# Moving the forget-gate log-sigmoid of the prologue into a tokens-on-partitions layout, with PE transposes there and back through the TURNED bank

A Trainium2 kernel in raw Bass, reviewed for correctness before it was run.

## The reference

~~~python
import jax, jax.numpy as jnp
from jax import lax
import numpy as np
D_MODEL = 2048
BATCH = 1
SEQ = 256
DEPTH = 1
DEC_BATCH = 1
DEC_SEQ = 64
PAST_LEN = 128
CHUNK = 64
N_PAST_CHUNKS = 8
A_REACH = N_PAST_CHUNKS * CHUNK
HEAD_DIM = 128
H_A = 8
H_B = 8
W_A = H_A * HEAD_DIM
W_B = H_B * HEAD_DIM
REL_CLIP = 128
N_REL = 2 * REL_CLIP + 1
D_FF = 4 * D_MODEL
D_PLE = 256
Q_BLOCK = 128
RMS_EPS = 1e-6
D_IN = 3 * W_A + 3 * W_B + H_B + 2 * D_MODEL
SPLITS = [int(s) for s in np.cumsum([W_A, W_A, W_A, W_B, W_B, W_B, H_B, D_MODEL])]
SCALE = HEAD_DIM ** -0.5
NEG = -1e30
kernel_name = 'hybrid_chunkband_fox_stream_step'
def rmsnorm(x, g):
    x32 = x.astype(jnp.float32)
    y = x32 * lax.rsqrt(jnp.mean(x32 * x32, axis=-1, keepdims=True) + RMS_EPS)
    return (y * g.astype(jnp.float32)).astype(x.dtype)
def heads(t, h):
    return t.reshape(t.shape[:-1] + (h, HEAD_DIM))
def mix_inputs(h, g_mix, w_in, b_f):
    n = rmsnorm(h, g_mix)
    u = n @ w_in
    qa, ka, va, qb, kb, vb, fl, ga, gb = jnp.split(u, SPLITS, axis=-1)
    logf = jax.nn.log_sigmoid(fl.astype(jnp.float32) + b_f.astype(jnp.float32))
    return (heads(qa, H_A), heads(ka, H_A), heads(va, H_A),
            heads(qb, H_B), heads(kb, H_B), heads(vb, H_B), logf, ga, gb)
def rel_bias_lookup(table, dist):
    idx = np.clip(dist, -REL_CLIP, REL_CLIP) + REL_CLIP
    return jnp.take(table.astype(jnp.float32), jnp.asarray(idx), axis=1)
def band_attn_prompt(q, k, v, table):
    b, s, h, d = q.shape
    nc = s // CHUNK
    n_off = N_PAST_CHUNKS + 1
    qc = q.reshape(b, nc, CHUNK, h, d)
    pad = jnp.zeros((b, A_REACH, h, d), k.dtype)
    kp = jnp.concatenate([pad, k], axis=1).reshape(b, nc + N_PAST_CHUNKS, CHUNK, h, d)
    vp = jnp.concatenate([pad.astype(v.dtype), v], axis=1).reshape(b, nc + N_PAST_CHUNKS, CHUNK, h, d)
    scores = jnp.concatenate(
        [jnp.einsum('bcihd,bcjhd->bhcij', qc, kp[:, j:j + nc]) for j in range(n_off)],
        axis=-1).astype(jnp.float32) * SCALE
    kk = np.arange(n_off * CHUNK)
    k_chunk = kk // CHUNK - N_PAST_CHUNKS
    k_pos = k_chunk * CHUNK + kk % CHUNK
    q_pos = np.arange(CHUNK)
    bias = rel_bias_lookup(table, q_pos[:, None] - k_pos[None, :])
    valid = (np.arange(nc)[:, None] + k_chunk[None, :]) >= 0
    scores = jnp.where(valid[None, None, :, None, :], scores + bias[:, None], NEG)
    probs = jax.nn.softmax(scores, axis=-1).astype(v.dtype)
    out = sum(jnp.einsum('bhcij,bcjhd->bcihd', probs[..., j * CHUNK:(j + 1) * CHUNK], vp[:, j:j + nc])
              for j in range(n_off))
    return out.reshape(b, s, h, d)
def band_attn_sample(q, k_new, v_new, k_cache, v_cache, table):
    t = q.shape[1]
    L = k_cache.shape[1]
    k = jnp.concatenate([k_cache.astype(k_new.dtype), k_new], axis=1)
    v = jnp.concatenate([v_cache.astype(v_new.dtype), v_new], axis=1)
    scores = jnp.einsum('bqhd,bkhd->bhqk', q, k).astype(jnp.float32) * SCALE
    k_pos = np.concatenate([np.arange(L) - L, np.arange(t)])
    bias = rel_bias_lookup(table, np.arange(t)[:, None] - k_pos[None, :])
    probs = jax.nn.softmax(scores + bias[None], axis=-1).astype(v.dtype)
    out = jnp.einsum('bhqk,bkhd->bqhd', probs, v)
    return out, k[:, -L:], v[:, -L:]
def fox_prompt(q, k, v, logf):
    b, s, h, d = q.shape
    nb = s // Q_BLOCK
    Fk = jnp.cumsum(logf, axis=1).transpose(0, 2, 1)
    qb = q.reshape(b, nb, Q_BLOCK, h, d).transpose(1, 0, 2, 3, 4)
    Fq = Fk.reshape(b, h, nb, Q_BLOCK).transpose(2, 0, 1, 3)
    qpos = jnp.arange(s).reshape(nb, Q_BLOCK)
    kpos = jnp.arange(s)
    def block(args):
        qi, fqi, pi = args
        sc = (jnp.einsum('bqhd,bkhd->bhqk', qi, k).astype(jnp.float32) * SCALE
              + (fqi[..., None] - Fk[:, :, None, :]))
        sc = jnp.where(pi[:, None] >= kpos[None, :], sc, NEG)
        p = jax.nn.softmax(sc, axis=-1).astype(v.dtype)
        return jnp.einsum('bhqk,bkhd->bqhd', p, v)
    out = lax.map(block, (qb, Fq, qpos))
    return out.transpose(1, 0, 2, 3, 4).reshape(b, s, h, d)
def fox_sample(q, k_new, v_new, lf_new, k_cache, v_cache, lf_cache):
    t = q.shape[1]
    L = k_cache.shape[1]
    k = jnp.concatenate([k_cache.astype(k_new.dtype), k_new], axis=1)
    v = jnp.concatenate([v_cache.astype(v_new.dtype), v_new], axis=1)
    lf = jnp.concatenate([lf_cache.astype(jnp.float32), lf_new], axis=1)
    F = jnp.cumsum(lf, axis=1).transpose(0, 2, 1)
    sc = (jnp.einsum('bqhd,bkhd->bhqk', q, k).astype(jnp.float32) * SCALE
          + (F[:, :, L:, None] - F[:, :, None, :]))
    mask = (L + np.arange(t))[:, None] >= np.arange(L + t)[None, :]
    sc = jnp.where(mask[None, None], sc, NEG)
    p = jax.nn.softmax(sc, axis=-1).astype(v.dtype)
    return jnp.einsum('bhqk,bkhd->bqhd', p, v)
def finish_layer(h, oa, ob, ga, gb, ple, w_a_proj, w_b_proj, w_o, g_mlp, w_up, w_down,
                 g_ple, w_ple_gate, w_ple_proj):
    ya = oa.reshape(oa.shape[:2] + (W_A,)) @ w_a_proj
    yb = ob.reshape(ob.shape[:2] + (W_B,)) @ w_b_proj
    m = jax.nn.sigmoid(ga) * ya + jax.nn.sigmoid(gb) * yb
    h = h + m @ w_o
    a = rmsnorm(h, g_mlp) @ w_up
    h = h + jnp.square(jax.nn.relu(a)) @ w_down
    gate = jax.nn.sigmoid(rmsnorm(h, g_ple) @ w_ple_gate)
    return h + (ple.astype(h.dtype) @ w_ple_proj) * gate
def setup_inputs(seed: int = 0) -> dict:
    key = jax.random.key(seed)
    ks = jax.random.split(key, 32)
    f32 = jnp.float32
    la = min(A_REACH, PAST_LEN)
    def nrm(k, shape, scale=1.0):
        return jax.random.normal(k, shape, f32) * scale
    def gain(k, shape):
        return 1.0 + 0.05 * jax.random.normal(k, shape, f32)
    return {
        'x_prompt': nrm(ks[0], (BATCH, SEQ, D_MODEL)),
        'x_sample': nrm(ks[1], (DEC_BATCH, DEC_SEQ, D_MODEL)),
        'p_prompt': nrm(ks[2], (DEPTH, BATCH, SEQ, D_PLE)),
        'p_sample': nrm(ks[3], (DEPTH, DEC_BATCH, DEC_SEQ, D_PLE)),
        'cache_a_k': nrm(ks[4], (DEPTH, DEC_BATCH, la, H_A, HEAD_DIM)),
        'cache_a_v': nrm(ks[5], (DEPTH, DEC_BATCH, la, H_A, HEAD_DIM)),
        'cache_b_k': nrm(ks[6], (DEPTH, DEC_BATCH, PAST_LEN, H_B, HEAD_DIM)),
        'cache_b_v': nrm(ks[7], (DEPTH, DEC_BATCH, PAST_LEN, H_B, HEAD_DIM)),
        'cache_b_logf': jax.nn.log_sigmoid(3.0 + nrm(ks[8], (DEPTH, DEC_BATCH, PAST_LEN, H_B))),
        'g_mix': gain(ks[9], (DEPTH, D_MODEL)),
        'w_in': nrm(ks[10], (DEPTH, D_MODEL, D_IN), D_MODEL ** -0.5),
        'b_f': 3.0 + 0.5 * jax.random.normal(ks[11], (DEPTH, H_B), f32),
        'rel_bias': nrm(ks[12], (DEPTH, H_A, N_REL), 0.1),
        'w_a_proj': nrm(ks[13], (DEPTH, W_A, D_MODEL), W_A ** -0.5),
        'w_b_proj': nrm(ks[14], (DEPTH, W_B, D_MODEL), W_B ** -0.5),
        'w_o': nrm(ks[15], (DEPTH, D_MODEL, D_MODEL), D_MODEL ** -0.5),
        'g_mlp': gain(ks[16], (DEPTH, D_MODEL)),
        'w_up': nrm(ks[17], (DEPTH, D_MODEL, D_FF), D_MODEL ** -0.5),
        'w_down': nrm(ks[18], (DEPTH, D_FF, D_MODEL), D_FF ** -0.5),
        'g_ple': gain(ks[19], (DEPTH, D_MODEL)),
        'w_ple_gate': nrm(ks[20], (DEPTH, D_MODEL, D_MODEL), D_MODEL ** -0.5),
        'w_ple_proj': nrm(ks[21], (DEPTH, D_PLE, D_MODEL), D_PLE ** -0.5),
        'g_final': gain(ks[22], (D_MODEL,)),
    }
def reference(x_prompt, x_sample, p_prompt, p_sample, cache_a_k, cache_a_v, cache_b_k,
              cache_b_v, cache_b_logf, g_mix, w_in, b_f, rel_bias, w_a_proj, w_b_proj, w_o,
              g_mlp, w_up, w_down, g_ple, w_ple_gate, w_ple_proj, g_final):
    sa_kp, sa_vp, sb_kp, sb_vp, sb_lp = [], [], [], [], []
    sa_ks, sa_vs, sb_ks, sb_vs, sb_ls = [], [], [], [], []
    hp, hs = x_prompt, x_sample
    for i in range(DEPTH):
        qa, ka, va, qb, kb, vb, lf, ga, gb = mix_inputs(hp, g_mix[i], w_in[i], b_f[i])
        oa = band_attn_prompt(qa, ka, va, rel_bias[i])
        ob = fox_prompt(qb, kb, vb, lf)
        la = min(A_REACH, hp.shape[1])
        sa_kp.append(ka[:, -la:])
        sa_vp.append(va[:, -la:])
        sb_kp.append(kb)
        sb_vp.append(vb)
        sb_lp.append(lf)
        hp = finish_layer(hp, oa, ob, ga, gb, p_prompt[i], w_a_proj[i], w_b_proj[i], w_o[i],
                          g_mlp[i], w_up[i], w_down[i], g_ple[i], w_ple_gate[i], w_ple_proj[i])
        qa, ka, va, qb, kb, vb, lf, ga, gb = mix_inputs(hs, g_mix[i], w_in[i], b_f[i])
        oa, nka, nva = band_attn_sample(qa, ka, va, cache_a_k[i], cache_a_v[i], rel_bias[i])
        ob = fox_sample(qb, kb, vb, lf, cache_b_k[i], cache_b_v[i], cache_b_logf[i])
        sa_ks.append(nka)
        sa_vs.append(nva)
        sb_ks.append(kb)
        sb_vs.append(vb)
        sb_ls.append(lf)
        hs = finish_layer(hs, oa, ob, ga, gb, p_sample[i], w_a_proj[i], w_b_proj[i], w_o[i],
                          g_mlp[i], w_up[i], w_down[i], g_ple[i], w_ple_gate[i], w_ple_proj[i])
    y_prompt = rmsnorm(hp, g_final)
    y_sample = rmsnorm(hs, g_final)
    return (y_prompt, y_sample,
            jnp.stack(sa_kp), jnp.stack(sa_vp), jnp.stack(sb_kp), jnp.stack(sb_vp), jnp.stack(sb_lp),
            jnp.stack(sa_ks), jnp.stack(sa_vs), jnp.stack(sb_ks), jnp.stack(sb_vs), jnp.stack(sb_ls))
_drawn_inputs = setup_inputs
def setup_inputs(seed=0):
    import zlib
    import numpy as np
    out = dict(_drawn_inputs(seed))
    spreads = {}
    factors = {'cache_b_logf': 20.643, 'rel_bias': 7.67, 'g_ple': 22.38}
    for name, (base, spread) in spreads.items():
        noise = np.random.default_rng([zlib.crc32(name.encode()), seed]).standard_normal(out[name].shape)
        drawn = base * np.exp(spread * noise) if base else spread * noise
        out[name] = __import__('jax').numpy.asarray(drawn.astype(out[name].dtype))
    for name, factor in factors.items():
        out[name] = (out[name] * factor).astype(out[name].dtype)
    return out
~~~

## The kernel before

This version passed the check below.

Parts that the change does not touch are left out, as marked.

~~~python
import numpy as np
import concourse.bass as bass
from concourse import mybir
F32 = mybir.dt.float32
F32R = mybir.dt.float32r
ALU = mybir.AluOpType
ACT = mybir.ActivationFunctionType
AX_X = mybir.AxisListType.X
P = 128
D_MODEL = 2048
HEADS = 8
HD = 128
PAST = 128
NEW = 64
SEQ = 256
TOK = NEW + SEQ
KEYS = PAST + TOK
KB = D_MODEL // P
D_FF = 4 * D_MODEL
QUARTERS = D_FF // D_MODEL
D_PLE = 256
CHUNK = 64
SLAB_KB = 8
SLAB = SLAB_KB * P
SLOTS = 4
EPS = 1e-6
SCALE = HD ** -0.5
NEG = -1e30
REL_CLIP = 128
BIAS_ROW = 384
S0, S1 = 0, PAST + NEW
P0, P1, P2 = S1, S1 + P, S1 + P + SEQ
UNITS = 2 * HEADS
T_UNIT = 0
T_MERGE = T_UNIT + 3 * UNITS
T_OUT = T_MERGE + 3 * KB
T_FF = T_OUT + KB
T_PLE = T_FF + QUARTERS * 2 * KB
T_GATE = T_PLE + 2
T_END = T_GATE + KB
MIX, MLP, PLE, FINAL = range(4)
HEAD = 3
HEAD_SLABS = [2 * t for t in range(HEAD)] + [2 * t + 1 for t in range(HEAD)]
HEAD_BANKS = (2, 3, 0)
X_CHUNKS = ((0, 1), (1, 1), (2, 2), (4, 4), (8, 4), (12, 4))
HALF_BLOCKS = SLAB_KB // 2
HALF_SLAB = SLAB // 2
WF_GROUPS = 4
WF_STEP = P // WF_GROUPS
LAST_TOK = TOK - 2 * P
Y_BLOCKS = 4
HALF_KB = KB // 2
Y_PIECES = ((0, 0), (0, 1), (1, 0), (1, 1), (2, 0), (2, 1), (0, 2), (0, 3), (1, 2), (1, 3))
Y_COLS = (0, D_MODEL, 2 * D_MODEL)
Y_BANKS = (0, 1, 6, 7, 4 + (T_GATE + KB - 1) % 2)
SUM_BANKS = (2, 3, 4 + T_GATE % 2)
class Panel:
# ... lines 58 to 60 left out
    def plus(self, n):
        return Panel(self.first + n, self.stride, self.turn)
    def count(self, per=1, add=0):
        fixed = per * self.first + add
        return fixed + self.turn * (per * self.stride) if self.stride else fixed
# ... lines 66 to 68 left out
class Unit:
    def __init__(self, head, mixer):
        self.head, self.mixer = head, mixer
    def count(self, per=1, add=0):
        return self.head * (2 * per) + (per * self.mixer + add)
def hybrid_layer(nc, io):
    from contextlib import ExitStack
    with ExitStack() as ctx:
        def sb(name, shape, dt=F32):
            return ctx.enter_context(nc.sbuf_tensor(name, shape, dt))
        def sem(name):
            return ctx.enter_context(nc.semaphore(name))
        def under(name, shape, dt=F32):
            guard = nc.sbuf_tensor(name, shape, dt)
            t = guard.__enter__()
            guard.__exit__(None, None, None)
            return t
        w_raw = sb("w_raw", [P, SLOTS, SLAB])
        w_hi = sb("w_hi", [P, SLOTS, SLAB], F32R)
        w_lo = sb("w_lo", [P, SLOTS, SLAB], F32R)
        x_hi = sb("x_hi", [P, KB * TOK], F32R)
        x_lo = sb("x_lo", [P, KB * TOK], F32R)
        ple_part = under("ple_part", [P, KB * TOK])
        o_hi = sb("o_hi", [P, KB * TOK], F32R)
        o_lo = sb("o_lo", [P, KB * TOK], F32R)
        y_rows = under("y_rows", [P, 2 * D_MODEL + D_MODEL // 2])
        m_hi = sb("m_hi", [P, KB * TOK], F32R)
        wf_raw = sb("wf_raw", [P, KB * HEADS])
        wf = sb("wf", [P, KB * HEADS])
        m_lo = sb("m_lo", [P, KB * TOK], F32R)
        b_f = sb("b_f", [HEADS, 1])
        ident = sb("ident", [P, P])
        ones = sb("ones", [P, P])
        rstd = sb("rstd", [P, TOK])
        mean = sb("mean", [P, TOK])
        ssq = sb("ssq", [P, TOK])
        sq = sb("sq", [P, TOK])
        eps = sb("eps", [P, 1])
        neg_max = sb("neg_max", [P, 3])
        unused = sb("unused", [P, 1])
        exp_sum = sb("exp_sum", [P, 3])
        inv_sum = sb("inv_sum", [P, 3])
        f_query = sb("f_query", [P, 3])
        tmp = sb("tmp", [P, 6 * TOK])
        gains_h = under("gains_h", [P, 4 * KB + KB * TOK])
        gains, h = gains_h[:, 0:4 * KB], gains_h[:, 4 * KB:]
        gains_kept = sb("gains_kept", [P, 4 * KB])
        q_t = [sb(f"q_t{m}", [P, TOK]) for m in range(2)]
        k_t = [sb(f"k_t{m}", [P, KEYS]) for m in range(2)]
# ... lines 118 to 126 left out
        banks = ctx.enter_context(nc.psum_tensor("banks", [P, 8, 512], F32))
        SCORES, SAMPLE, VALUES, TURNED = 4, 5, 6, 7
        SUMS = VALUES
        GATE_BANK = 4
        FORGET = SAMPLE
        o_acc = banks[:, VALUES, 0:TOK]
        bias_rows = nc.dram_tensor("bias_rows", [HEADS, P, 2 * P], F32).ap()
        f_rows = nc.dram_tensor("f_rows", [HEADS, KEYS], F32).ap()
        def blk(t, n, count=1):
            return t[:, bass.ds(n * TOK, count * TOK)]
        def tm(n, count=1):
            return tmp[:, n * TOK:(n + count) * TOK]
        def squares(c):
            return ple_part[:, c * 4 * TOK:(c + 1) * 4 * TOK]
        def gain(which, n):
            return gains[:, bass.ds(n + which * KB, 1)]
        def f32(ap):
            return ap.bitcast(F32)
        s_slab = [sem(f"slab_loaded{i}") for i in range(SLOTS)]
        s_whi = sem("slab_hi_ready")
        s_wlo = sem("slab_lo_ready")
        s_mul = sem("slab_multiplied")
        s_acc = sem("acc_read")
        s_x = [sem(f"x_chunk_loaded{i}") for i in range(len(X_CHUNKS))]
        s_half = [sem(f"first_half_slab_loaded{i}") for i in range(HEAD)]
        s_half_hi = sem("first_half_slab_hi_ready")
        s_half_lo = sem("first_half_slab_lo_ready")
        s_wf = sem("forget_weights_loaded")
        s_wf_g = sem("forget_weights_gained")
        s_fmul = sem("forget_parts_multiplied")
        s_fcopy = sem("forget_parts_copied")
        s_fadd = sem("forget_parts_added")
        s_facc = sem("forget_logits_read")
        s_forget = sem("forget_inputs_loaded")
        s_h = sem("h_loaded")
        s_const = sem("constants_ready")
        s_zero = sem("pads_zeroed")
        s_eps = sem("eps_ready")
        s_xhi = sem("x_hi_ready")
        s_xlo = sem("x_split")
        s_ohi = sem("o_hi_ready")
        s_olo = sem("o_split")
        s_mhi = sem("m_hi_ready")
        s_mlo = sem("m_split")
        s_sq = sem("square_ready")
        s_ssq = sem("square_sum_ready")
        s_sqp = sem("square_sums_cleared")
        s_sqa = sem("x_squares_scalar")
        s_sqd = sem("x_squares_added")
        s_sum = sem("token_sum_ready")
        s_row_root = sem("row_roots_ready")
        s_row_rstd = sem("row_rstd_ready")
# ... lines 179 to 216 left out
        s_pass = sem("wait_passed")
        def acc_count(t, add=1):
            return t.count(1, add - (2 if t.first >= T_GATE else 0))
        def token_half(t, half):
# ... lines 221 to 239 left out
        @block.sync
        def _(sp):
            def load_x(c):
                first, blocks = X_CHUNKS[c]
                cols = slice(first * TOK, (first + blocks) * TOK)
                sp.dma_start(h[:, cols], io["x_t"][:, cols]).then_inc(s_x[c], 16)
            def load_slab(s, slot):
                sp.dma_start(w_raw[:, slot, :], s).then_inc(s_slab[slot], 16)
            w = io["w_slabs"]
            sp.dma_start(gains_h[:, 0:4 * KB + TOK], io["gains_x"]).then_inc(s_x[0], 16)
            load_x(1)
            sp.dma_start(w_raw[:, 1, 0:HALF_SLAB], w[1][:, 0:HALF_SLAB]).then_inc(s_half[1], 16)
            load_x(3)
            for s in range(HEAD):
                sp.dma_start(w_raw[:, s, HALF_SLAB:SLAB], w[s][:, HALF_SLAB:SLAB]).then_inc(s_slab[s], 16)
            load_x(4)
            load_slab(w[3], 3)
            load_x(5)
            sp.dma_start(b_f[:, :], io["b_f"]).then_inc(s_forget, 16)
            sp.dma_start(logf[:, 0:PAST], io["logf_cache_t"]).then_inc(s_forget, 16)
            slabs = 2 * T_END
            first = SLOTS + (slabs - SLOTS) % SLOTS
            for s in range(SLOTS, first):
                sp.wait_ge(s_wlo, s - SLOTS + 1)
                load_slab(w[s], s % SLOTS)
            with sp.Fori(0, (slabs - first) // SLOTS) as i:
                for j in range(SLOTS):
                    s = first + j
                    split = sp.snap(i * SLOTS + (s - SLOTS + 1))
                    sp.wait_ge(s_wlo, split)
                    load_slab(w[bass.ds(i * SLOTS + s, 1)].rearrange("a p n -> (a p) n"), s % SLOTS)
            for pair in range(len(Y_PIECES) // 2):
                rows, group = Y_PIECES[2 * pair]
                cols = slice(group * Y_BLOCKS * P, (group + 2) * Y_BLOCKS * P)
                src = y_rows[:, Y_COLS[rows] + cols.start:Y_COLS[rows] + cols.stop]
                sp.wait_ge(s_scaled[0], pair + 1)
                sp.wait_ge(s_scaled[1], pair + 1)
                dst = io["y"][rows * P:rows * P + P, cols] if rows < 2 else io["y_last"]
                sp.dma_start(dst, src).then_inc(s_stored, 16)
            sp.wait_ge(s_stored, 16 * (len(Y_PIECES) // 2))
        @block.tensor
        def _(pe):
            def multiply(t, hi, lo, ready=None, value=None, bank_read=False, second=None, between=None, base=0):
                pe_bank = base + t.half
                if bank_read:
# ... lines 285 to 303 left out
            def token_sums(n, value):
                pe.wait_ge(s_ssq, value)
                nc.tensor.matmul(banks[:, SUMS, 0:TOK], ones[:, :], ssq[:, :], start=True, stop=True).then_inc(s_sum, 1)
            def scores(u):
                m = u.mixer
                q, k, v = q_t[m], k_t[m], v_t[m]
                pe.wait_ge(s_acc, u.count(3, T_UNIT + 3))
                pe.wait_ge(s_ld[m], u.head * 80 + 80)
                after(pe, s_logit, u.count(2))
                nc.tensor.matmul(banks[:, SCORES, 0:P], q[:, NEW:NEW + P], k[:, S1:S1 + P], start=True, stop=True)
                nc.tensor.matmul(banks[:, SCORES, P:P + SEQ], q[:, NEW + P:TOK], k[:, S1:KEYS], start=True, stop=True)
                nc.tensor.matmul(banks[:, SAMPLE, S0:S1], q[:, 0:P], k[:, 0:S1], start=True, stop=True).then_inc(s_score, 1)
            def turn(u):
                pe.wait_ge(s_prob, u.count(3, 2))
                after(pe, s_tcopy, u.count())
                b = banks[:, TURNED, 0:3 * P]
                nc.tensor.transpose(b[:, 0:P], probs[:, P0:P1], ident[:, :])
                nc.tensor.transpose(b[:, P:2 * P], probs[:, P1:P1 + P], ident[:, :])
                nc.tensor.transpose(b[:, 2 * P:3 * P], probs[:, P1 + P:P2], ident[:, :]).then_inc(s_turn, 1)
            def attend(u):
                pe.wait_ge(s_tcopy, u.count(1, 1))
                pe.wait_ge(s_sturned, u.count(1, 1))
                pe.wait_ge(s_vrows, u.count(1, 1))
                after(pe, s_olo, u.count())
                vc = v_cache[u.mixer]
                new, first, second = (v_rows[:, j * HD:(j + 1) * HD] for j in range(3))
                nc.tensor.matmul(o_acc[:, 0:NEW], vc[:, :], probs_t[:, 0:NEW], start=True, stop=False)
                nc.tensor.matmul(o_acc[:, 0:NEW], new, probs_t[:, NEW:P], start=False, stop=True)
                nc.tensor.matmul(o_acc[:, NEW:TOK], first, probs_t[:, P:3 * P], start=True, stop=False)
                nc.tensor.matmul(o_acc[:, NEW + P:TOK], second, probs_t[:, 3 * P:4 * P], start=False, stop=True).then_inc(s_pv, 1)
            def mix_in(t, between=None, bank_read=False):
                multiply(t, x_hi, x_lo, between=between, bank_read=bank_read)
            def unit(t, earlier, before, turned=None):
                mix_in(t)
                if earlier:
                    attend(earlier)
                scores(before)
                mix_in(t.plus(1))
                mix_in(t.plus(2), between=turned)
            def merge(t, first=False):
                multiply(t, o_hi, o_lo, s_olo if first else None, UNITS, second=2 + t.half)
            def head_step(t, k, slot):
                out = banks[:, HEAD_BANKS[t], 0:TOK]
                ws, xs = slice(k % SLAB_KB * P, (k % SLAB_KB + 1) * P), slice(k * TOK, (k + 1) * TOK)
                nc.tensor.matmul(out, w_hi[:, slot, ws], x_hi[:, xs], start=k == 0, stop=False)
                nc.tensor.matmul(out, w_hi[:, slot, ws], x_lo[:, xs], start=False, stop=False)
                return nc.tensor.matmul(out, w_lo[:, slot, ws], x_hi[:, xs], start=False, stop=k == KB - 1)
            def forget_parts():
                for first in range(0, KB, WF_GROUPS):
# ... lines 353 to 369 left out
                        mm = head_step(t, k, t)
                    if first:
                        mm.then_inc(s_mul, 1)
            pe.wait_ge(s_wf_g, 1)
            pe.wait_ge(s_x[len(X_CHUNKS) - 1], 16)
            forget_parts()
            for t in range(HEAD):
                s = HEAD + t
                for k in range(SLAB_KB, KB):
                    if t == 0:
                        pe.wait_ge(s_xlo, k + 1)
                    if k == SLAB_KB:
                        pe.wait_ge(s_wlo, s + 1)
                    mm = head_step(t, k, s % SLOTS)
                mm.then_inc(s_mul, 1)
            pe.wait_ge(s_const, 3)
            token_sums(0, 1)
            mix_in(Panel(T_UNIT + 3))
            pe.wait_ge(s_facc, 1)
            scores(Unit(0, 0))
            mix_in(Panel(T_UNIT + 4))
            mix_in(Panel(T_UNIT + 5))
            turn(Unit(0, 0))
            unit(Panel(T_UNIT + 6), Unit(0, 0), Unit(0, 1))
            unit(Panel(T_UNIT + 9), Unit(0, 1), Unit(1, 0))
            with pe.Fori(2, HEADS - 1) as i:
                t = Panel(T_UNIT, 6, i)
                unit(t, Unit(i - 1, 0), Unit(i - 1, 1))
                unit(t.plus(3), Unit(i - 1, 1), Unit(i, 0))
            unit(Panel(T_MERGE - 6), Unit(HEADS - 2, 0), Unit(HEADS - 2, 1))
            unit(Panel(T_MERGE - 3), Unit(HEADS - 2, 1), Unit(HEADS - 1, 0), lambda: turn(Unit(HEADS - 1, 0)))
            last = Unit(HEADS - 1, 1)
            def last_scores():
                attend(Unit(HEADS - 1, 0))
                scores(last)
            mix_in(Panel(T_MERGE), between=last_scores)
            mix_in(Panel(T_MERGE + 1), between=lambda: turn(last))
            attend(last)
            merge(Panel(T_MERGE + 2), first=True)
            mix_in(Panel(T_MERGE + 3))
# ... lines 410 to 441 left out
            for s in range(4):
# ... lines 443 to 455 left out
                mm.then_inc(s_mul, 1)
            def gate(t, between=None):
                multiply(t, x_hi, x_lo, between=between, base=GATE_BANK)
            pe.wait_ge(s_pread, 3)
# ... lines 460 to 464 left out
            def turn_piece(n):
                rows, group = Y_PIECES[n]
                for j in range(Y_BLOCKS):
# ... lines 468 to 471 left out
                    else:
                        nc.tensor.transpose(out, tokens_of(h, rows, block + HALF_KB), ident[:, :])
                        tr = nc.tensor.transpose(out[0:LAST_TOK], tokens_of(h, rows, block)[:, P - LAST_TOK:P], ident[:, :])
                tr.then_inc(s_turned_y, 1)
            ready_pieces = len(Y_BANKS) - 1
            pe.wait_ge(s_ssq, 3 * KB)
# ... lines 478 to 506 left out
        def _(act):
# ... lines 508 to 522 left out
            def load_unit(u):
# ... lines 524 to 529 left out
                if m == 0:
                    rows = head(bias_rows)
                    act.dma_start(bias[0][:, 0:S1], rows[:, 0:S1]).then_inc(s_ld[0], 16)
                    act.dma_start(bias[0][:, P0:P1], rows[:, P:2 * P]).then_inc(s_ld[0], 16)
                    act.dma_start(bias[0][:, P1:P2], rows[:, :]).then_inc(s_ld[0], 16)
                else:
                    after(act, s_bias[1], i * 3)
                    act.dma_start(f_keys[:, :], f_rows[bass.ds(i, 1), :].broadcast_to([P, KEYS])).then_inc(s_ld[1], 16)
                    act.dma_start(f_query[:, 1:3], bass.AP(tensor=f_rows.tensor, offset=i * KEYS + S1,
                                                           ap=[[1, P], [P, 2]]),
                                  allow_slow_non_contiguous=True).then_inc(s_ld[1], 16)
                    act.dma_start(f_query[0:NEW, 0:1], bass.AP(tensor=f_rows.tensor, offset=i * KEYS + PAST,
                                                               ap=[[1, NEW], [1, 1]]),
                                  allow_slow_non_contiguous=True).then_inc(s_ld[1], 16)
                act.dma_start(k_t[m][:, 0:PAST], head(io["k_cache_t"][m])).then_inc(s_ld[m], 16)
                act.dma_start(v_cache[m][:, :], head(io["v_cache"][m])).then_inc(s_ld[m], 16)
            def store_kv(u):
                m, i = u.mixer, u.head
                act.wait_ge(s_acc, u.count(3, T_UNIT + 3))
                for j, src in ((0, k_t[m][:, PAST:KEYS]), (1, v_t[m][:, NEW:NEW + TOK])):
                    out = io["kv_t"][2 * m + j][bass.ds(i, 1)].rearrange("a p n -> (a p) n")
# ... lines 551 to 557 left out
            def copy_turned(u, number):
                act.wait_ge(s_turn, number)
                after(act, s_pv, u.count())
                nc.scalar.activation(probs_t[:, P:4 * P], banks[:, TURNED, 0:3 * P], ACT.Copy).then_inc(s_tcopy, 1)
            def split_output(u):
                stand(act, s_pv, u.count(1, 1))
                nc.scalar.activation(blk(o_hi, u.head + HEADS * u.mixer), o_acc, ACT.Copy).then_inc(s_ohi, 1)
            act.dma_start(w_raw[:, 0, 0:HALF_SLAB], io["w_slabs"][0][:, 0:HALF_SLAB]).then_inc(s_half[0], 16)
            first, blocks = X_CHUNKS[2]
            cols = slice(first * TOK, (first + blocks) * TOK)
            act.dma_start(h[:, cols], io["x_t"][:, cols]).then_inc(s_x[2], 16)
            act.dma_start(w_raw[:, 2, 0:HALF_SLAB], io["w_slabs"][2][:, 0:HALF_SLAB]).then_inc(s_half[2], 16)
            act.dma_start(wf_raw[:, :], io["w_forget"]).then_inc(s_wf, 16)
            act.wait_ge(s_const, 3)
            ready_root()
            def split_x(c):
                first, blocks = X_CHUNKS[c]
                act.wait_ge(s_x[c], 16)
                for n in range(first, first + blocks):
                    nc.scalar.activation(blk(x_hi, n), blk(h, n), ACT.Copy, scale=gain(MIX, n)).then_inc(s_xhi, 1)
            def split_first_half(s):
                act.wait_ge(s_half[s], 16)
# ... lines 580 to 598 left out
            square(2)
            square(3)
            split_slab(5)
            rel = io["rel_rows"]
            act.dma_start(bias_rows, bass.AP(tensor=rel.tensor, offset=P - 1, ap=[[BIAS_ROW, HEADS], [-1, P], [1, 2 * P]])).then_inc(s_brow, 16)
            act.dma_start(io["rolled"][0], io["cache_a_k"][PAST - CHUNK:PAST, :]).then_inc(s_out, 16)
            act.dma_start(io["rolled"][1], io["cache_a_v"][PAST - CHUNK:PAST, :]).then_inc(s_out, 16)
            split_weights(Panel(3))
            act.wait_ge(s_fmul, 1)
            for g in range(1, WF_GROUPS):
                nc.scalar.activation(tm(2 + g)[0:HEADS], banks[g * WF_STEP:g * WF_STEP + HEADS, FORGET, 0:TOK], ACT.Copy).then_inc(s_fcopy, 1)
            root(1)
            act.wait_ge(s_xlo, KB)
            act.wait_ge(s_ssq, 1)
            act.wait_ge(s_brow, 16)
            load_unit(Unit(0, 0))
            split_weights(Panel(4))
            act.wait_ge(s_fdve, 3)
            nc.scalar.activation(tm(3)[0:HEADS], tm(2)[0:HEADS], ACT.Exp, scale=-1.0).then_inc(s_fact, 1)
            split_weights(Panel(5))
            store_kv(Unit(0, 0))
            exps(Unit(0, 0))
            act.wait_ge(s_fdve, 4)
            nc.scalar.activation(tm(5)[0:HEADS], tm(4)[0:HEADS], ACT.Ln).then_inc(s_fact, 1)
            split_weights(Panel(6))
            act.wait_ge(s_fdve, 14)
            act.dma_start(f_rows, f_sum[0:HEADS, :]).then_inc(s_fst, 16)
            act.dma_start(io["logf_t"], logf[:, PAST:KEYS]).then_inc(s_out, 16)
            split_weights(Panel(7), (0,))
            copy_turned(Unit(0, 0), 1)
            act.wait_ge(s_fst, 16)
            load_unit(Unit(0, 1))
            split_weights(Panel(7), (1,))
            def unit(t, earlier, before, this, whole=False):
                split_weights(t.plus(2))
                split_output(earlier)
                store_kv(before)
                exps(before)
                load_unit(this)
                split_weights(t.plus(3))
                split_weights(t.plus(4), (0,))
                if whole:
                    copy_turned(before, 2)
                split_weights(t.plus(4), (1,))
# ... lines 643 to 650 left out
            def sigmoid(t, src, dst):
                act.wait_ge(s_acc, acc_count(t))
                nc.scalar.activation(tm(dst), tm(src), ACT.Sigmoid).then_inc(s_gate, 1)
            def merged(n):
                stand(act, s_merged, n + 1)
                nc.scalar.activation(blk(m_hi, n), tm(4), ACT.Copy).then_inc(s_mhi, 1)
            def merge(t, n):
                split_weights(t.plus(2))
# ... lines 659 to 681 left out
            act.wait_ge(s_kv[1], 32 * HEADS)
            act.dma_start(h[:, :], io["x_t"]).then_inc(s_h, 16)
            with act.Fori(1, KB // 2) as i:
                t = Panel(T_MERGE, 6, i)
                merge(t, i * 2)
                merge(t.plus(3), i * 2 + 1)
            def residual(t, n, which):
                stand(act, s_acc, acc_count(t))
                nc.scalar.activation(blk(x_hi, n), blk(h, n), ACT.Copy, scale=gain(which, n)).then_inc(s_xhi, 1)
            with act.Fori(0, KB // 2) as i:
                for j in range(2):
# ... lines 693 to 695 left out
            def hidden(t, number, n):
                split_weights(t.plus(2))
                stand(act, s_sqr, number + 1)
                nc.scalar.activation(blk(o_hi, n), tm(1), ACT.Copy).then_inc(s_ohi, 1)
            act.wait_ge(s_mul, 2 * T_FF)
            act.wait_ge(s_xlo, 2 * KB)
            act.dma_start(tm(4, 2), io["p_t"]).then_inc(s_p, 16)
            ready_root()
            split_weights(Panel(T_FF + 2))
            root(2)
            act.wait_ge(s_sqr, 1)
            nc.scalar.activation(blk(o_hi, 0), tm(1), ACT.Copy).then_inc(s_ohi, 1)
            act.wait_ge(s_p, 16)
            nc.scalar.activation(m_hi[:, 0:2 * TOK], tm(4, 2), ACT.Copy).then_inc(s_mhi, 1)
            hidden(Panel(T_FF + 1), 1, 1)
            with act.Fori(1, KB // 2) as i:
# ... lines 712 to 763 left out
        def _(dve):
# ... lines 765 to 807 left out
            def split_output(u):
                dve.wait_ge(s_ohi, u.count(1, 1))
                n = u.head + HEADS * u.mixer
                nc.vector.tensor_tensor(blk(o_lo, n), o_acc, f32(blk(o_hi, n)), ALU.subtract).then_inc(s_olo, 1)
            def by_block(t, first, count, stride, at):
                return t[:, first:first + count * stride].rearrange("p (n c) -> p n c", n=count)[:, :, at:at + 32]
            def turn_values(u, rows=range(4)):
                if 0 in rows:
                    after(dve, s_pv, u.count())
                    dve.wait_ge(s_acc, u.count(3, T_UNIT + 3))
                for i in rows:
                    for j in range(4):
                        src = by_block(v_t[u.mixer][32 * i:32 * i + 32], 0, 3, P, 32 * j)
                        tr = nc.vector.transpose(by_block(v_rows[32 * j:32 * j + 32], 0, 3, P, 32 * i), src)
                if 3 in rows:
                    tr.then_inc(s_vrows, 1)
            def turn_prompt(u):
                dve.wait_ge(s_prob, u.count(3, 2))
                after(dve, s_pv, u.count())
                for i in range(4):
                    for j in range(4):
                        src = by_block(probs[32 * i:32 * i + 32], P0, 3, P, 32 * j)
                        tr = nc.vector.transpose(by_block(probs_t[32 * j:32 * j + 32], P, 3, P, 32 * i), src)
                tr.then_inc(s_tcopy, 1)
            def turn_sample(u):
                dve.wait_ge(s_prob, u.count(3, 3))
                after(dve, s_pv, u.count())
                for i in range(NEW // 32):
                    for j in range(4):
                        src = by_block(probs[32 * i:32 * i + 32, 32 * j:32 * j + P], 0, 2, NEW, 0)
                        tr = nc.vector.transpose(by_block(probs_t[32 * j:32 * j + 32], 0, 2, NEW, 32 * i), src)
                tr.then_inc(s_sturned, 1)
            def split_slab(s):
                dve.wait_ge(s_whi, s + 1)
                nc.vector.tensor_tensor(w_lo[:, s % SLOTS, :], w_raw[:, s % SLOTS, :], f32(w_hi[:, s % SLOTS, :]), ALU.subtract).then_inc(s_wlo, 1)
            nc.vector.memset(f32(blk(m_lo, 8, 2)[:, 0:512]), 0.0).then_inc(s_idle, 1)
            nc.vector.memset(exp_sum[:, :], 1.0).then_inc(s_zero, 1)
# ... lines 845 to 849 left out
            def split_first_half(s):
                dve.wait_ge(s_half_hi, s + 1)
                nc.vector.tensor_tensor(w_lo[:, s, 0:HALF_SLAB], w_raw[:, s, 0:HALF_SLAB], f32(w_hi[:, s, 0:HALF_SLAB]),
                                        ALU.subtract).then_inc(s_half_lo, 1)
            split_first_half(0)
            dve.wait_ge(s_x[0], 16)
# ... lines 856 to 861 left out
            for s in range(HEAD):
                dve.wait_ge(s_whi, s + 1)
                nc.vector.tensor_tensor(w_lo[:, s, HALF_SLAB:SLAB], w_raw[:, s, HALF_SLAB:SLAB], f32(w_hi[:, s, HALF_SLAB:SLAB]),
                                        ALU.subtract).then_inc(s_wlo, 1)
            split_x(4)
            split_slab(3)
            dve.wait_ge(s_wf, 16)
            nc.vector.tensor_tensor(wf[:, :].rearrange("p (k c) -> p k c", c=HEADS), wf_raw[:, :].rearrange("p (k c) -> p k c", c=HEADS),
                                    gains[:, MIX * KB:(MIX + 1) * KB].unsqueeze(2).broadcast_to([P, KB, HEADS]), ALU.mult).then_inc(s_wf_g, 1)
            split_x(5)
            dve.wait_ge(s_sqa, 2)
            nc.vector.tensor_tensor(squares(0), squares(0), squares(1), ALU.add).then_inc(s_sqd, 1)
            split_slab(4)
            dve.wait_ge(s_sqa, 4)
            nc.vector.tensor_tensor(squares(2), squares(2), squares(3), ALU.add).then_inc(s_sqd, 1)
            dve.wait_ge(s_sqd, 2)
            nc.vector.tensor_tensor(squares(0), squares(0), squares(2), ALU.add).then_inc(s_sqd, 1)
            split_slab(5)
            dve.wait_ge(s_sqd, 3)
            nc.vector.tensor_tensor(blk(ple_part, 0, 2), blk(ple_part, 0, 2), blk(ple_part, 2, 2), ALU.add).then_inc(s_sqd, 1)
            dve.wait_ge(s_sqd, 4)
            nc.vector.tensor_tensor(ssq[:, :], blk(ple_part, 0), blk(ple_part, 1), ALU.add).then_inc(s_ssq, 1)
            split_weights(Panel(3))
            inverse_rms(1)
            def head_sum(t):
                dve.wait_ge(s_mul, HEAD + t + 1)
                return banks[:, HEAD_BANKS[t], 0:TOK]
            lf = [tm(n)[0:HEADS] for n in range(6)]
            dve.wait_ge(s_fadd, 2)
            nc.vector.tensor_tensor(lf[1], banks[0:HEADS, FORGET, 0:TOK], lf[3], ALU.add).then_inc(s_facc, 1)
            dve.wait_ge(s_facc, 1)
            nc.vector.tensor_tensor(lf[0], lf[1], rstd[0:HEADS, :], ALU.mult).then_inc(s_facc, 1)
            dve.wait_ge(s_xlo, KB)
            dve.wait_ge(s_ssq, 1)
            dve.wait_ge(s_fmul, 1)
            for m in range(2):
                nc.vector.memset(v_t[m][:, 0:NEW], 0.0).then_inc(s_zero, 1)
            evacuate(Panel(T_UNIT), Unit(0, 0), 0, head_sum(0))
            evacuate(Panel(T_UNIT + 1), Unit(0, 0), 1, head_sum(1))
            split_weights(Panel(4), (0,))
            evacuate(Panel(T_UNIT + 2), Unit(0, 0), 2, head_sum(2))
            def step(ins, n):
                ins.then_inc(s_fdve, 1)
                dve.wait_ge(s_fdve, n)
            dve.wait_ge(s_facc, 2)
            dve.wait_ge(s_forget, 32)
            step(nc.vector.tensor_scalar(lf[1], lf[0], b_f[:, 0:1], None, ALU.add), 1)
            step(nc.vector.scalar_tensor_tensor(out=lf[2], in0=lf[1], scalar=-1.0, in1=lf[1], op0=ALU.mult, op1=ALU.max), 2)
            step(nc.vector.memset(sq[0:HEADS, 0:SEQ], 1.0), 3)
            split_weights(Panel(4), (1,))
            dve.wait_ge(s_fact, 1)
            step(nc.vector.tensor_scalar(lf[4], lf[3], 1.0, None, ALU.add), 4)
            step(nc.vector.tensor_scalar(lf[0], lf[4], -1.0, None, ALU.add), 5)
            step(nc.vector.tensor_scalar(lf[2], lf[0], 1e-30, None, ALU.max), 6)
            step(nc.vector.reciprocal(lf[2], lf[2]), 7)
            logits(Unit(0, 0))
            evacuate(Panel(T_UNIT + 3), Unit(0, 1), 0)
            split_weights(Panel(5), (0,))
            invert(Unit(0, 0))
            split_weights(Panel(5), (1,))
            dve.wait_ge(s_fact, 2)
            step(nc.vector.tensor_tensor(lf[5], lf[5], lf[2], ALU.mult), 8)
            step(nc.vector.tensor_tensor(lf[5], lf[5], lf[3], ALU.mult), 9)
            step(nc.vector.scalar_tensor_tensor(out=lf[0], in0=lf[0], scalar=0.0, in1=lf[3], op0=ALU.is_equal, op1=ALU.mult), 10)
            step(nc.vector.tensor_tensor(lf[5], lf[5], lf[0], ALU.add), 11)
            step(nc.vector.scalar_tensor_tensor(out=logf[:, PAST:KEYS], in0=lf[1], scalar=0.0, in1=lf[5], op0=ALU.min, op1=ALU.subtract), 12)
            one = sq[0:HEADS, 0:SEQ]
            step(nc.vector.tensor_tensor_scan(f_sum[0:HEADS, 0:S1], one[:, 0:S1], logf[:, 0:S1], 0.0, ALU.mult, ALU.add), 13)
            step(nc.vector.tensor_tensor_scan(f_sum[0:HEADS, S1:KEYS], one, logf[:, S1:KEYS], 0.0, ALU.mult, ALU.add), 14)
            evacuate(Panel(T_UNIT + 4), Unit(0, 1), 1)
            split_weights(Panel(6))
            evacuate(Panel(T_UNIT + 5), Unit(0, 1), 2)
            dve.wait_ge(s_zero, 3)
            turn_values(Unit(0, 0))
            turn_sample(Unit(0, 0))
            split_weights(Panel(7))
            def unit(t, earlier, before, this, whole=False):
                evacuate(t, this, 0)
                split_weights(t.plus(2), (0,))
                split_output(earlier)
                logits(before)
                split_weights(t.plus(2), (1,))
                invert(before)
                turn_values(before)
                evacuate(t.plus(1), this, 1)
                split_weights(t.plus(3), (0,))
                if not whole:
                    turn_prompt(before)
                split_weights(t.plus(3), (1,))
# ... lines 951 to 961 left out
            def gate_logits(t, dst, base=0):
                nc.vector.tensor_tensor(tm(dst), summed(t, base), rstd[:, :], ALU.mult).then_inc(s_acc, 1)
            def merge(t, n):
                acc = summed(t)
                dve.wait_ge(s_gate, n * 2 + 2)
                nc.vector.tensor_tensor(tm(4), acc, tm(1), ALU.mult).then_inc(s_branch, 1)
                nc.vector.tensor_tensor(tm(5), banks[:, 2 + t.half, 0:TOK], tm(3), ALU.mult).then_inc(s_acc, 1)
                dve.wait_ge(s_branch, n + 1)
                dve.wait_ge(s_acc, acc_count(t))
                nc.vector.tensor_tensor(tm(4), tm(4), tm(5), ALU.add).then_inc(s_merged, 1)
                dve.wait_ge(s_mhi, n + 1)
                nc.vector.tensor_tensor(blk(m_lo, n), tm(4), f32(blk(m_hi, n)), ALU.subtract).then_inc(s_mlo, 1)
            def merge_all(t, n):
                gate_logits(t, 0)
# ... lines 976 to 1000 left out
            def add_to_h(t, n):
                nc.vector.tensor_tensor(blk(h, n), summed(t), blk(h, n), ALU.add).then_inc(s_acc, 1)
            dve.wait_ge(s_h, 16)
            with dve.Fori(0, KB // 2) as i:
# ... lines 1005 to 1009 left out
            def hidden(t, number, n):
                acc = summed(t)
                nc.vector.scalar_tensor_tensor(out=tm(0), in0=acc, scalar=0.0, in1=rstd[:, :],
                                               op0=ALU.max, op1=ALU.mult).then_inc(s_acc, 1)
                dve.wait_ge(s_ohi, number + (UNITS + 1))
                nc.vector.tensor_tensor(blk(o_lo, n), tm(1), f32(blk(o_hi, n)), ALU.subtract).then_inc(s_olo, 1)
            inverse_rms(2)
            hidden(Panel(T_FF), 0, 0)
            split_weights(Panel(T_FF + 2))
            dve.wait_ge(s_mhi, KB + 1)
            nc.vector.tensor_tensor(m_lo[:, 0:2 * TOK], tm(4, 2), f32(m_hi[:, 0:2 * TOK]), ALU.subtract).then_inc(s_mlo, 2)
            hidden(Panel(T_FF + 1), 1, 1)
            split_weights(Panel(T_FF + 3))
# ... lines 1023 to 1162 left out
def kernel(**inputs):
# ... lines 1164 to 1217 left out
    io = {n: nc.dram_tensor("in_" + n, v.shape, F32, kind="ExternalInput").ap() for n, v in arrays.items()}
    io |= {n: nc.dram_tensor("out_" + n, s, F32, kind="ExternalOutput").ap() for n, s in outputs.items()}
# ... lines 1220 to 1236 left out
~~~

## The change

The log-sigmoid chain over the forget logits ran on 8 partitions by 320 columns, so most Vector and Scalar lanes were idle. The change transposes the logits on the PE into `[128, 3 * 8]` columns and adds a broadcast bias. It runs the chain on those short rows and transposes the result back into `logf` for the two scans. Three overlapping token windows (0, 128, 192) cover the 320 tokens, and the surrounding evacuations, weight splits and logits are reordered to hide the two round trips.

~~~diff
--- before.py
+++ after.py
@@ -95,9 +95,10 @@
         m_hi = sb("m_hi", [P, KB * TOK], F32R)
         wf_raw = sb("wf_raw", [P, KB * HEADS])
         wf = sb("wf", [P, KB * HEADS])
         m_lo = sb("m_lo", [P, KB * TOK], F32R)
-        b_f = sb("b_f", [HEADS, 1])
+        b_f = sb("b_f", [P, HEADS])
+        lf_cols = sb("lf_cols", [P, 6 * 3 * HEADS])
         ident = sb("ident", [P, P])
         ones = sb("ones", [P, P])
         rstd = sb("rstd", [P, TOK])
         mean = sb("mean", [P, TOK])
@@ -141,8 +142,15 @@
         def gain(which, n):
             return gains[:, bass.ds(n + which * KB, 1)]
         def f32(ap):
             return ap.bitcast(F32)
+        LF_TOKENS = (0, P, TOK - P)
+        def lf_col(n):
+            return lf_cols[:, n * 3 * HEADS:(n + 1) * 3 * HEADS]
+        def lf_turned():
+            return banks[:, TURNED, 0:3 * HEADS]
+        def lf_back():
+            return banks[0:HEADS, TURNED, P:P + TOK]
         s_slab = [sem(f"slab_loaded{i}") for i in range(SLOTS)]
         s_whi = sem("slab_hi_ready")
         s_wlo = sem("slab_lo_ready")
         s_mul = sem("slab_multiplied")
@@ -156,8 +164,10 @@
         s_fmul = sem("forget_parts_multiplied")
         s_fcopy = sem("forget_parts_copied")
         s_fadd = sem("forget_parts_added")
         s_facc = sem("forget_logits_read")
+        s_fturn = sem("forget_logits_turned")
+        s_fback = sem("forget_logs_turned_back")
         s_forget = sem("forget_inputs_loaded")
         s_h = sem("h_loaded")
         s_const = sem("constants_ready")
         s_zero = sem("pads_zeroed")
@@ -254,9 +264,10 @@
                 sp.dma_start(w_raw[:, s, HALF_SLAB:SLAB], w[s][:, HALF_SLAB:SLAB]).then_inc(s_slab[s], 16)
             load_x(4)
             load_slab(w[3], 3)
             load_x(5)
-            sp.dma_start(b_f[:, :], io["b_f"]).then_inc(s_forget, 16)
+            bf = io["b_f"]
+            sp.dma_start(b_f[:, :], bass.AP(tensor=bf.tensor, offset=0, ap=[[0, P], [1, HEADS]])).then_inc(s_forget, 16)
             sp.dma_start(logf[:, 0:PAST], io["logf_cache_t"]).then_inc(s_forget, 16)
             slabs = 2 * T_END
             first = SLOTS + (slabs - SLOTS) % SLOTS
             for s in range(SLOTS, first):
@@ -330,8 +341,19 @@
                 nc.tensor.matmul(o_acc[:, 0:NEW], vc[:, :], probs_t[:, 0:NEW], start=True, stop=False)
                 nc.tensor.matmul(o_acc[:, 0:NEW], new, probs_t[:, NEW:P], start=False, stop=True)
                 nc.tensor.matmul(o_acc[:, NEW:TOK], first, probs_t[:, P:3 * P], start=True, stop=False)
                 nc.tensor.matmul(o_acc[:, NEW + P:TOK], second, probs_t[:, 3 * P:4 * P], start=False, stop=True).then_inc(s_pv, 1)
+            def turn_forget():
+                pe.wait_ge(s_facc, 2)
+                for n, first in enumerate(LF_TOKENS):
+                    out = lf_turned()[:, n * HEADS:(n + 1) * HEADS]
+                    tr = nc.tensor.transpose(out, tm(0)[0:HEADS, first:first + P], ident[0:HEADS, 0:HEADS])
+                tr.then_inc(s_fturn, 1)
+            def turn_forget_back():
+                pe.wait_ge(s_fdve, 12)
+                for n, first in enumerate(LF_TOKENS):
+                    tr = nc.tensor.transpose(lf_back()[:, first:first + P], lf_col(1)[:, n * HEADS:(n + 1) * HEADS], ident[:, :])
+                tr.then_inc(s_fback, 1)
             def mix_in(t, between=None, bank_read=False):
                 multiply(t, x_hi, x_lo, between=between, bank_read=bank_read)
             def unit(t, earlier, before, turned=None):
                 mix_in(t)
@@ -384,11 +406,12 @@
                 mm.then_inc(s_mul, 1)
             pe.wait_ge(s_const, 3)
             token_sums(0, 1)
             mix_in(Panel(T_UNIT + 3))
-            pe.wait_ge(s_facc, 1)
+            turn_forget()
             scores(Unit(0, 0))
             mix_in(Panel(T_UNIT + 4))
+            turn_forget_back()
             mix_in(Panel(T_UNIT + 5))
             turn(Unit(0, 0))
             unit(Panel(T_UNIT + 6), Unit(0, 0), Unit(0, 1))
             unit(Panel(T_UNIT + 9), Unit(0, 1), Unit(1, 0))
@@ -613,16 +636,16 @@
             act.wait_ge(s_brow, 16)
             load_unit(Unit(0, 0))
             split_weights(Panel(4))
             act.wait_ge(s_fdve, 3)
-            nc.scalar.activation(tm(3)[0:HEADS], tm(2)[0:HEADS], ACT.Exp, scale=-1.0).then_inc(s_fact, 1)
+            nc.scalar.activation(lf_col(3), lf_col(2), ACT.Exp, scale=-1.0).then_inc(s_fact, 1)
             split_weights(Panel(5))
             store_kv(Unit(0, 0))
             exps(Unit(0, 0))
             act.wait_ge(s_fdve, 4)
-            nc.scalar.activation(tm(5)[0:HEADS], tm(4)[0:HEADS], ACT.Ln).then_inc(s_fact, 1)
+            nc.scalar.activation(lf_col(5), lf_col(4), ACT.Ln).then_inc(s_fact, 1)
             split_weights(Panel(6))
-            act.wait_ge(s_fdve, 14)
+            act.wait_ge(s_fdve, 15)
             act.dma_start(f_rows, f_sum[0:HEADS, :]).then_inc(s_fst, 16)
             act.dma_start(io["logf_t"], logf[:, PAST:KEYS]).then_inc(s_out, 16)
             split_weights(Panel(7), (0,))
             copy_turned(Unit(0, 0), 1)
@@ -902,20 +925,23 @@
             evacuate(Panel(T_UNIT + 2), Unit(0, 0), 2, head_sum(2))
             def step(ins, n):
                 ins.then_inc(s_fdve, 1)
                 dve.wait_ge(s_fdve, n)
-            dve.wait_ge(s_facc, 2)
+            split_weights(Panel(4), (1,))
+            lf = [lf_col(n) for n in range(6)]
+            def heads(t):
+                return t.rearrange("p (n h) -> p n h", h=HEADS)
+            step(nc.vector.memset(sq[0:HEADS, 0:SEQ], 1.0), 1)
+            dve.wait_ge(s_fturn, 1)
             dve.wait_ge(s_forget, 32)
-            step(nc.vector.tensor_scalar(lf[1], lf[0], b_f[:, 0:1], None, ALU.add), 1)
-            step(nc.vector.scalar_tensor_tensor(out=lf[2], in0=lf[1], scalar=-1.0, in1=lf[1], op0=ALU.mult, op1=ALU.max), 2)
-            step(nc.vector.memset(sq[0:HEADS, 0:SEQ], 1.0), 3)
-            split_weights(Panel(4), (1,))
+            step(nc.vector.tensor_tensor(heads(lf[1]), heads(lf_turned()), b_f[:, :].unsqueeze(1).broadcast_to([P, 3, HEADS]), ALU.add), 2)
+            step(nc.vector.scalar_tensor_tensor(out=lf[2], in0=lf[1], scalar=-1.0, in1=lf[1], op0=ALU.mult, op1=ALU.max), 3)
+            logits(Unit(0, 0))
             dve.wait_ge(s_fact, 1)
             step(nc.vector.tensor_scalar(lf[4], lf[3], 1.0, None, ALU.add), 4)
             step(nc.vector.tensor_scalar(lf[0], lf[4], -1.0, None, ALU.add), 5)
             step(nc.vector.tensor_scalar(lf[2], lf[0], 1e-30, None, ALU.max), 6)
             step(nc.vector.reciprocal(lf[2], lf[2]), 7)
-            logits(Unit(0, 0))
             evacuate(Panel(T_UNIT + 3), Unit(0, 1), 0)
             split_weights(Panel(5), (0,))
             invert(Unit(0, 0))
             split_weights(Panel(5), (1,))
@@ -923,14 +949,17 @@
             step(nc.vector.tensor_tensor(lf[5], lf[5], lf[2], ALU.mult), 8)
             step(nc.vector.tensor_tensor(lf[5], lf[5], lf[3], ALU.mult), 9)
             step(nc.vector.scalar_tensor_tensor(out=lf[0], in0=lf[0], scalar=0.0, in1=lf[3], op0=ALU.is_equal, op1=ALU.mult), 10)
             step(nc.vector.tensor_tensor(lf[5], lf[5], lf[0], ALU.add), 11)
-            step(nc.vector.scalar_tensor_tensor(out=logf[:, PAST:KEYS], in0=lf[1], scalar=0.0, in1=lf[5], op0=ALU.min, op1=ALU.subtract), 12)
+            step(nc.vector.scalar_tensor_tensor(out=lf[1], in0=lf[1], scalar=0.0, in1=lf[5], op0=ALU.min, op1=ALU.subtract), 12)
+            evacuate(Panel(T_UNIT + 4), Unit(0, 1), 1)
+            split_weights(Panel(6), (0,))
+            dve.wait_ge(s_fback, 1)
+            step(nc.vector.tensor_copy(logf[:, PAST:KEYS], lf_back()), 13)
             one = sq[0:HEADS, 0:SEQ]
-            step(nc.vector.tensor_tensor_scan(f_sum[0:HEADS, 0:S1], one[:, 0:S1], logf[:, 0:S1], 0.0, ALU.mult, ALU.add), 13)
-            step(nc.vector.tensor_tensor_scan(f_sum[0:HEADS, S1:KEYS], one, logf[:, S1:KEYS], 0.0, ALU.mult, ALU.add), 14)
-            evacuate(Panel(T_UNIT + 4), Unit(0, 1), 1)
-            split_weights(Panel(6))
+            step(nc.vector.tensor_tensor_scan(f_sum[0:HEADS, 0:S1], one[:, 0:S1], logf[:, 0:S1], 0.0, ALU.mult, ALU.add), 14)
+            step(nc.vector.tensor_tensor_scan(f_sum[0:HEADS, S1:KEYS], one, logf[:, S1:KEYS], 0.0, ALU.mult, ALU.add), 15)
+            split_weights(Panel(6), (1,))
             evacuate(Panel(T_UNIT + 5), Unit(0, 1), 2)
             dve.wait_ge(s_zero, 3)
             turn_values(Unit(0, 0))
             turn_sample(Unit(0, 0))
~~~

## The check

The check is the build for the chip, then a run in the instruction-level simulator with its race detector on. The run must end, and the outputs must be finite and agree with the reference within bounds. The ways it can end:

A. it passes
B. a data race: two accesses to the same memory (SBUF, PSUM or DRAM) that nothing orders, a PSUM bank conflict among them
C. a semaphore race: a wait that different increments can meet, or an increment or clear that is not ordered with a wait and can change what the wait sees
D. deadlock or hang: instructions wait on each other for ever, whether the build finds the cycle, the simulator stops, or the run times out
E. NaN or inf turns up in an output or on the way
F. wrong values: finite, but they differ from the reference by more than the check allows
G. a read of memory that was never written or still holds another tile's data, or an access out of bounds
H. the build refuses the kernel: no space, an operand or instruction that the hardware rules do not allow, or a check of the builder such as low-precision accumulation
I. the chip stops the program with an error

## The review, before the run

**Bank TURNED (7): least trusted.** The change adds two uses of this bank ahead of `turn(Unit(0, 0))`.

- `turn_forget` writes columns 0:24. DVE step 2 reads them after `dve.wait_ge(s_fturn, 1)`.
- `turn_forget_back` waits for `s_fdve` 12, so it follows step 2. It writes partitions 0:8, columns 128:448.
- DVE step 13, `nc.vector.tensor_copy(logf[:, PAST:KEYS], lf_back())`, reads those columns after `s_fback`.

The next PE writer of bank 7 is `turn(Unit(0, 0))`, which transposes into `banks[:, TURNED, 0:3 * P]`. That overlaps the read on partitions 0:8, columns 128:384, so the write must wait until step 13 has finished. The waits between `turn_forget_back` and that write are these:

- `pe.wait_ge(s_fdve, 12)`: one short of step 13.
- `mix_in(Panel(T_UNIT + 5))`: needs slabs 10 and 11, so `s_wlo` 12, given by `split_weights(Panel(5), ...)` before step 8. Its bank needs panel 3 evacuated, also before step 8. Even `s_wlo` 13 or the evacuation of panel 4 would still precede step 13 in DVE order.
- `pe.wait_ge(s_prob, u.count(3, 2))`, value 2. The probabilities come from `exps(Unit(0, 0))` and `invert(Unit(0, 0))`. Both stand before the second `s_fact` hand-off, hence before step 13.
- `after(pe, s_tcopy, u.count())`: count 0, no constraint.

None of these follows step 13. The first DVE signals after the read are `s_fdve` 13 to 15 and then `s_wlo` 14, and the PE awaits none of them before `turn`. The 48 matmuls of panel 5 probably make the copy finish first, but that is timing and not order. It is also a PE write against a VectorE read in one bank and quadrant, which the Trainium skill's PSUM page lists as a collision. The old code had no reader of bank 7 before this `turn`, so its waits were enough then.

**Deadlock.** No cycle found.
- `turn_forget` needs `s_facc` 2, which DVE issues before it evacuates panel 0.
- DVE waits `s_fturn` after both halves of panel 4 are split. The PE needs only panel 3 to get there.
- `logits(Unit(0, 0))` needs scores, which follow `turn_forget` and three evacuations already done.
- ACT's Exp needs step 3 and its Ln needs step 4. Step 12 needs no work of the PE beyond panel 3 and the scores.
- `evacuate(Panel(T_UNIT + 4))` needs `mix_in(4)`, which precedes the PE's wait for 12.

**Counts.** The steps are numbered 1 to 15 without a gap. ACT waits 3, 4 and 15, matching |x|, 1+e and the second scan. `s_forget` still reaches 32. `s_acc` order is unchanged. Every `s_fdve` increment is DVE's.

**Bank 5.** `scores` used to wait `s_facc` 1 before overwriting FORGET. `turn_forget` now waits 2, which is stronger.

**tmp and lf_cols.** `tm(0)` is read by the PE after `s_facc` 2 and DVE then sees `s_fturn`. All 24 columns of each `lf_col` are written before they are read. The final `lf[1]` is complete at step 12, before the PE reads it.

**Shapes.** `[8,128]` with `ident[0:8,0:8]` gives `[128,8]`. `[128,8]` with `ident` gives `[8,128]`. Columns 128:448 fit a 512-column bank. Tokens 192 to 255 are written twice with equal values by in-order PE work. `ident` is covered by the earlier `s_const` wait.

**Bias load.** The zero-step partition dimension with 8 contiguous elements gives each partition all eight biases. `unsqueeze(1).broadcast_to` matches `(n h)`.

**Numerics.** Same formula, and the transposes only move fp32 values.

**Space.** `lf_cols` adds 576 bytes per partition and `b_f` at most 28. SBUF is nearly full by the visible tensors, a small risk. The `gains_h` overlay and the tensors allocated after it shift together.

A 9%, B 82%, C 1%, D 2%, E 1%, F 1%, G 1%, H 3%, I 0%.

Forecast: B

## The result

The version failed with a data race.

~~~text
PsumBankConflict: PSUM bank conflict (core 0): PE WRITE(banks) and the earlier DVE READ(banks) both use PSUM bank 7, partitions 0-31, and nothing orders them: the earlier instruction is DVE instruction #70 and engine PE is only synchronized with DVE instructions through #67. Two engines may not access one 2048-byte PSUM bank within the same 32-partition quadrant at the same time, reads included and whether or not their bytes overlap (here partitions 0-7 on DVE and 0-127 on PE): the bank is one single-ported RAM per partition and the hardware does not arbitrate. On trn2 the NEFF runs to completion and NRT reports TRAINIUM_NC_ERROR_TYPE_PSUM_COLLISION (NRT_EXEC_COMPLETED_WITH_ERR, code 1004), a colliding read can return corrupted data and a colliding Activation or DVE write is mostly dropped; measured for every pairing of a PE write, an Activation read or write and a DVE read or write in one block, clean across quadrants and across banks. Order the two with a semaphore wait, or put them on different banks. (neuron-cc's scheduler fences such pairs, in a pass concourse does not run; Tile serializes the accesses to each PSUM bank.)
Prior Instruction I-4735 : DVE TensorCopy wait:S[forget_logs_turned_back]>=1 out=[dt.float32@logf_set+128:[[448, 8], [1, 320]]] in=[dt.float32@banks_set+3712:[[4096, 8], [1, 320]]]  update:S[forget_step_vector]++1
Current Instruction I-496 :  PE Matmult wait:S[probs_ready]>=2 out=[dt.float32@banks_set+3584:[[4096, 128], [1, 128]]] in=[dt.float32@ident_set:[[128, 128], [1, 128]], dt.float32@probs_set+192:[[576, 128], [1, 128]]] start_tensor_calc=True stop_tensor_calc=True is_transpose=True tile_size=(128, 128) tile_position=(0, 0) 
~~~

## The repair

A later version passed the same check. Against the failing version:

~~~diff
--- before.py
+++ after.py
@@ -406,18 +406,19 @@
                 mm.then_inc(s_mul, 1)
             pe.wait_ge(s_const, 3)
             token_sums(0, 1)
             mix_in(Panel(T_UNIT + 3))
             turn_forget()
             scores(Unit(0, 0))
             mix_in(Panel(T_UNIT + 4))
             turn_forget_back()
             mix_in(Panel(T_UNIT + 5))
+            pe.wait_ge(s_fdve, 13)
             turn(Unit(0, 0))
             unit(Panel(T_UNIT + 6), Unit(0, 0), Unit(0, 1))
             unit(Panel(T_UNIT + 9), Unit(0, 1), Unit(1, 0))
             with pe.Fori(2, HEADS - 1) as i:
                 t = Panel(T_UNIT, 6, i)
                 unit(t, Unit(i - 1, 0), Unit(i - 1, 1))
                 unit(t.plus(3), Unit(i - 1, 1), Unit(i, 0))
             unit(Panel(T_MERGE - 6), Unit(HEADS - 2, 0), Unit(HEADS - 2, 1))
             unit(Panel(T_MERGE - 3), Unit(HEADS - 2, 1), Unit(HEADS - 1, 0), lambda: turn(Unit(HEADS - 1, 0)))
~~~

## Why

**The fault.** The change gives PSUM bank 7 (`TURNED`) a new Vector reader and leaves the next PE writer of that bank with its old waits.

- `turn_forget_back()` writes `lf_back()`, which is partitions 0:8, columns 128:448 of bank 7.
- The reader is DVE step 13, `step(nc.vector.tensor_copy(logf[:, PAST:KEYS], lf_back()), 13)`.
- The next PE writer is `turn(Unit(0, 0))`, into `banks[:, TURNED, 0:3 * P]`.

The tool's two instructions match these lines. The prior one reads `banks_set+3712` over 8 partitions and 320 columns. Bank 7 starts at 7 * 512 = 3584, and 3712 - 3584 = 128, so this is the step 13 copy. It waits for `forget_logs_turned_back` and increments `forget_step_vector`.

The current one is a transpose writing `banks_set+3584` from `probs_set+192`. `P0` is 128 + 64 = 192, so it is the first transpose of `turn`. Its wait is `probs_ready>=2`, which for `Unit(0, 0)` is `pe.wait_ge(s_prob, u.count(3, 2))`.

**Why nothing orders them.** In PE order, `turn_forget_back()` waits for `s_fdve` 12, then `mix_in(Panel(T_UNIT + 5))` runs, then `turn(Unit(0, 0))`. In DVE order, step 12 is followed by `evacuate(Panel(T_UNIT + 4), Unit(0, 1), 1)`, `split_weights(Panel(6), (0,))` and only then step 13.

The PE therefore knows of step 12. Panel 5 needs slabs 10 and 11 and an older evacuation, both earlier in DVE order than step 8. The probabilities stand before step 8 too.

The message says PE is synchronized through DVE instruction #67 and the read is #70. That fits step 12 as #67, with the evacuation and one half-panel split between, if each of those is one instruction. The bodies of `evacuate` and `split_weights` are left out, so this numbering is an inference.

The first transpose writes columns 0:128 and shares no byte with the copy. The checker objects because both use bank 7 in partitions 0-31. The second and third transposes, at columns 128:384, would also overwrite bytes the copy reads.

The tool lists the read as the earlier access. In the simulated run the copy had thus come first, by timing only.

**The repair.** It adds one line before `turn(Unit(0, 0))`: `pe.wait_ge(s_fdve, 13)`. The thirteenth increment of `s_fdve` hangs on the copy itself through `ins.then_inc(s_fdve, 1)`, so this `turn` cannot write bank 7 until the read has completed. All three transposes of that `turn` follow the wait.

This is a cure, since it adds the missing order. It makes no cycle: of the PE's work, step 13 needs `s_fback`, panel 4 and what precedes them, and the PE has issued all of it before the new wait. The later version passed the same check. All other lines in the repair's diff are context.

**Not settled.** No run shows wrong values, or how close the copy and the transposes come in time. Moving `lf_back()` to a bank whose next PE writer already waits for something DVE signals after step 13 would be another candidate (not run); a bank that is merely rewritten later would still rest on timing.

## On a chip

Yes, if the copy and the transposes overlap in time: the PSUM page of the Trainium skill says a PE write and a Vector read in one bank and quadrant raise `PSUM_COLLISION` (status 1004) and that the colliding read mostly gets wrong data. A copy that ran late could also read probabilities in place of forget logs, as the column ranges in the code show. Panel 5's matmuls stand between `turn_forget_back()` and `turn` in PE order and may hide it by timing; no chip run is shown.

## The review in hindsight

The review was right in both letter and place. The deciding step was to take the next PE writer of bank 7, `turn(Unit(0, 0))`, and test each wait before it against step 13: "None of these follows step 13." It gave the exact shortfall, `pe.wait_ge(s_fdve, 12)` being "one short of step 13", and the repair waits for 13 in front of that same `turn`.

It also refused to take the matmuls of panel 5 as order ("that is timing and not order"). The tool's message bears this out, since it lists the read as the earlier access and still reports the pair.

The review led with the overlap of columns 128:384. The pair reported was the first transpose, at columns 0:128, which conflicts by bank and quadrant alone. The review named that ground as well, so this is no flaw in its reasoning. The run stopped at this conflict, but the later version, which differs by one wait, passed, so the review's clearing of deadlock, counts, shapes and space also held.

## What to carry to other kernels

When a change borrows a PSUM bank for an extra round trip, find the next instruction on each other engine that touches that bank, and show that a wait at or before it on that engine is met only after the borrower's last read has finished. A wait for the value that released the borrower's write does not cover the read that follows it. Reckon by bank and 32-partition quadrant, not by columns: here the first conflicting write shared no byte with the read. Work that happens to lie between the two is not order.
